# A change to a kernel

A Trainium2 kernel in Tile. Each change is traced through the code before it is run; then its result is given, and at the end why.

## The inputs

From the reference program:

~~~python
D_MODEL = 1024
BATCH = 1
SEQ = 1024
DEPTH = 1
SB_HEADS = 8
SB_HEAD_DIM = 64
SB_WIDTH = SB_HEADS * SB_HEAD_DIM
Q_BLOCK = 128
HG_HEADS = 4
HG_KEY_DIM = 128
HG_VAL_DIM = 128
HG_KEY_WIDTH = HG_HEADS * HG_KEY_DIM
HG_WIDTH = HG_HEADS * HG_VAL_DIM
HG_CHUNK = 64
MIX_WIDTH = SB_WIDTH + HG_WIDTH
FFN_HIDDEN = -(-8 * D_MODEL // (3 * 256)) * 256
IN_SIZES = (SB_WIDTH, SB_WIDTH, SB_WIDTH, HG_KEY_WIDTH, HG_KEY_WIDTH,
            HG_WIDTH, HG_WIDTH, D_MODEL, D_MODEL)
IN_WIDTH = sum(IN_SIZES)
EPS = 1e-6
kernel_name = "stickbreaking_hgrn2_gated_hybrid_block"
_drawn_inputs = setup_inputs
def setup_inputs(seed: int = 0) -> dict:
    key = jax.random.key(seed)
    ks = jax.random.split(key, 13)
    n = jax.random.normal
    f32 = jnp.float32
    return {
        "x": n(ks[0], (BATCH, SEQ, D_MODEL), f32),
        "norm1_g": 1.0 + 0.02 * n(ks[1], (DEPTH, D_MODEL), f32),
        "w_in": n(ks[2], (DEPTH, D_MODEL, IN_WIDTH), f32) * D_MODEL ** -0.5,
        "q_norm_g": 1.0 + 0.02 * n(ks[3], (DEPTH, SB_HEAD_DIM), f32),
        "k_norm_g": 1.0 + 0.02 * n(ks[4], (DEPTH, SB_HEAD_DIM), f32),
        "lb_table": 0.5 * n(ks[5], (DEPTH + 1, HG_KEY_WIDTH), f32),
        "hg_norm_g": 1.0 + 0.02 * n(ks[6], (DEPTH, HG_VAL_DIM), f32),
        "w_branch": n(ks[7], (DEPTH, MIX_WIDTH, D_MODEL), f32) * SB_WIDTH ** -0.5,
        "w_out": n(ks[8], (DEPTH, D_MODEL, D_MODEL), f32) * D_MODEL ** -0.5,
        "norm2_g": 1.0 + 0.02 * n(ks[9], (DEPTH, D_MODEL), f32),
        "w_ffn_gate": n(ks[10], (DEPTH, D_MODEL, FFN_HIDDEN), f32) * D_MODEL ** -0.5,
        "w_ffn_up": n(ks[11], (DEPTH, D_MODEL, FFN_HIDDEN), f32) * D_MODEL ** -0.5,
        "w_ffn_down": n(ks[12], (DEPTH, FFN_HIDDEN, D_MODEL), f32) * FFN_HIDDEN ** -0.5,
    }
def setup_inputs(seed=0):
    import zlib
    import numpy as np
    out = dict(_drawn_inputs(seed))
    spreads = {}
    factors = {'norm1_g': 3.997,
     'q_norm_g': 23.23,
     'k_norm_g': 32.13,
     'lb_table': 2.899,
     'hg_norm_g': 8.0,
     'norm2_g': 12.999}
    for name, (base, spread) in spreads.items():
        noise = np.random.default_rng([zlib.crc32(name.encode()), seed]).standard_normal(out[name].shape)
        drawn = base * np.exp(spread * noise) if base else spread * noise
        out[name] = __import__('jax').numpy.asarray(drawn.astype(out[name].dtype))
    for name, factor in factors.items():
        out[name] = (out[name] * factor).astype(out[name].dtype)
    return out
~~~

## The kernel

This version passes the check below. Parts that the changes do not touch are left out, as marked.

~~~python
from contextlib import ExitStack
import concourse.bass as bass
import concourse.tile as tile
from concourse import mybir
from concourse._compat import with_exitstack
from concourse.masks import make_identity
F32 = mybir.dt.float32
F32R = mybir.dt.float32r
I8 = mybir.dt.int8
U8 = mybir.dt.uint8
AF = mybir.ActivationFunctionType
ALU = mybir.AluOpType
PSUM = bass.MemoryType.PSUM
DRAM = bass.MemoryType.DRAM
P = 128
S = 1024
D = 1024
KT = D // P
HALF = 512
NFT = 22
NP = NFT // 2
EPS = 1e-6
NEG = -float(2.0**100)
LEVELS = [64, 32, 16, 8, 4, 2, 1]
GROUP = 3
ORDER = [1, 6, 2, 5, 7, 4, 3]
NGATE = 10
NT = 9
NA = 8
V_N1, V_N2, V_Q, V_K, V_HG, V_LB = 0, 8, 16, 17, 18, 19
V_W = 27
@with_exitstack
def hybrid_block(ctx: ExitStack, tc, xT, wi, wb, wo, wg, wu, wd, vec, outT):
    nc = tc.nc
    nc.scalar.preload_act_table_set("natural_log_exp_and_others")
    const = ctx.enter_context(tc.tile_pool(name="const", bufs=1))
    wpool = ctx.enter_context(tc.tile_pool(name="wpool", bufs=4))
    psum_st = ExitStack()
    psum = psum_st.enter_context(tc.tile_pool(name="psum", bufs=2, space=PSUM))
    dpool = ctx.enter_context(tc.tile_pool(name="dpool", bufs=1, space=DRAM))
    def bank(tag, bufs):
        return psum.tile([P, 512], F32, tag=tag, bufs=bufs, name=tag)
    def pj():
        return bank("pj", 2)
    def pz():
        return bank("z", 3)
    def pm():
        return bank("ms", 3)
    vt = const.tile([P, V_W], F32, name="vt")
    nc.sync.dma_start(vt, vec)
    def load_w(src, pool=None):
        t = (pool or wpool).tile([P, 1024], F32, tag="w", bufs=2, name="w32")
        nc.sync.dma_start(t, src)
        return t
    def split(src, pool=None, hi_eng="act", tags=("oh", "ol")):
        pool = pool or wpool
        hi = pool.tile([P, 512], F32R, tag=tags[0], name=tags[0])
        lo = pool.tile([P, 512], F32R, tag=tags[1], name=tags[1])
        if hi_eng == "pool":
            nc.gpsimd.tensor_scalar(hi, src, 1.0, 0.0, op0=ALU.mult, op1=ALU.add)
        else:
            nc.scalar.copy(hi, src)
        nc.vector.tensor_tensor(lo, src, hi.bitcast(F32), op=ALU.subtract)
        return hi, lo
    def get_w(src, hi_eng="act"):
        t = load_w(src)
        return [split(t[:, 512 * i:512 * i + 512], hi_eng=hi_eng) for i in range(2)]
    c1 = ExitStack()
    const1 = c1.enter_context(tc.tile_pool(name="const1", bufs=1, side="right"))
    ident = const1.tile([P, P], F32, name="ident")
    make_identity(nc, ident)
    ident_r = const1.tile([P, P], F32R, name="ident_r")
    nc.vector.tensor_copy(ident_r, ident)
    ones_r = const.tile([P, P], F32R, name="ones_r")
    bones_r = const1.tile([P, P], F32R, name="bones_r")
    mask_r = const1.tile([P, P], F32R, name="mask_r")
    eps_t = const.tile([P, 1], F32, name="eps_t")
    one_t = const.tile([P, 1], F32, name="one_t")
    qg = const.tile([P, 1], F32, name="qg")
    lb = const.tile([P, 4], F32, name="lb")
    omlb = const.tile([P, 4], F32, name="omlb")
    nomlb = const.tile([P, 4], F32, name="nomlb")
    lvl_mask = []
    nc.vector.memset(eps_t, EPS)
    nc.vector.memset(one_t, 1.0)
    with tc.tile_pool(name="setup", bufs=1) as sp:
        t = sp.tile([P, P], F32, tag="t", name="t")
        nc.vector.memset(t, 1.0)
        nc.vector.tensor_copy(ones_r, t)
        t2 = sp.tile([P, P], F32, tag="t2", name="t2")
        nc.vector.memset(t2, 0.0)
        nc.vector.memset(t2[0:64, 0:64], 1.0)
        nc.vector.memset(t2[64:128, 64:128], 1.0)
        nc.vector.tensor_copy(bones_r, t2)
        t3 = sp.tile([P, P], F32, tag="t3", name="t3")
        nc.gpsimd.memset(t3, NEG)
        nc.gpsimd.affine_select(
            out=t3, in_=t3, pattern=[[1, P]], compare_op=ALU.is_ge, fill=0.0,
            base=0, channel_multiplier=-1)
        nc.vector.tensor_copy(mask_r, t3)
        for m in LEVELS:
            mk = const1.tile([P, 4, 64 // m, m], I8, name=f"mk{m}")
            nc.gpsimd.memset(mk, 1.0)
            nc.gpsimd.affine_select(
                out=mk, in_=mk, pattern=[[0, 4], [-2 * m, 64 // m], [0, m]],
                compare_op=ALU.is_ge, fill=0.0, base=0, channel_multiplier=1)
            nc.gpsimd.affine_select(
                out=mk, in_=mk, pattern=[[0, 4], [2 * m, 64 // m], [0, m]],
                compare_op=ALU.is_ge, fill=0.0, base=m - 1, channel_multiplier=-1)
# ... lines 110 to 112 left out
        mx = sp.tile([P, 4], F32, tag="mx", name="mx")
        e0 = sp.tile([P, 4], F32, tag="e0", name="e0")
        e1 = sp.tile([P, 4], F32, tag="e1", name="e1")
# ... lines 116 to 125 left out
    def hs(h):
        return slice(h * HALF, (h + 1) * HALF)
    def mm3(out, w, kts, a, h, first=True, last=True):
        n = len(kts)
        for i, (kw, ka) in enumerate(kts):
            hi, lo = w[kw // 4]
            ws = slice(kw % 4 * P, (kw % 4 + 1) * P)
            nc.tensor.matmul(out, hi[:, ws], a[ka][0][:, hs(h)], start=first and i == 0, stop=False)
            nc.tensor.matmul(out, hi[:, ws], a[ka][1][:, hs(h)], start=False, stop=False)
            nc.tensor.matmul(out, lo[:, ws], a[ka][0][:, hs(h)], start=False,
                             stop=last and i == n - 1)
    full = [(k, k) for k in range(KT)]
    def rstd_of(dst, ss, n):
        nc.scalar.activation(dst, ss, AF.Ln, bias=eps_t, scale=1.0 / n)
        nc.scalar.activation(dst, dst, AF.Exp, scale=-0.5)
    def block_norm(src, gcol, dst, tmp):
        for h in range(2):
            ss = pm()
            for k in range(KT):
                sq = tmp.tile([P, HALF], F32, tag="sq", name="sq")
                sh = tmp.tile([P, HALF], F32R, tag="sqh", name="sqh")
                sl = tmp.tile([P, HALF], F32R, tag="sql", name="sql")
                nc.scalar.activation(sq, src[k][:, hs(h)], AF.Square)
                nc.gpsimd.tensor_scalar(sh, sq, 1.0, 0.0, op0=ALU.mult, op1=ALU.add)
                nc.vector.tensor_tensor(sl, sq, sh.bitcast(F32), op=ALU.subtract)
                nc.tensor.matmul(ss, ones_r, sh, start=k == 0, stop=False)
                nc.tensor.matmul(ss, ones_r, sl, start=False, stop=k == KT - 1)
            r = tmp.tile([P, HALF], F32, tag="rs", name="rs")
            rstd_of(r, ss, D)
            for k in range(KT):
                y = tmp.tile([P, HALF], F32, tag="sq", name="y")
                nc.vector.scalar_tensor_tensor(
                    y, src[k][:, hs(h)], vt[:, gcol + k:gcol + k + 1], r,
                    op0=ALU.mult, op1=ALU.mult)
                hi, lo = dst[k]
                nc.scalar.copy(hi[:, hs(h)], y)
                nc.vector.tensor_tensor(lo[:, hs(h)], y, hi[:, hs(h)].bitcast(F32),
                                        op=ALU.subtract)
    def a_set(pool):
        return [(pool.tile([P, S], F32R, name=f"ah{k}"), pool.tile([P, S], F32R, name=f"al{k}"))
                for k in range(KT)]
    o_d = [dpool.tile([P, S], F32, name=f"o_d{i}") for i in range(KT)]
    sig_d = [dpool.tile([P, S], F32, name=f"sig_d{i}") for i in range(2 * KT)]
    act_d = [dpool.tile([P, 4 * HALF], F32, name=f"act_d{i}") for i in range(NP)]
    h_d = [dpool.tile([P, S], F32, name=f"h_d{i}") for i in range(KT)]
    xst = ExitStack()
    xn = a_set(xst.enter_context(tc.tile_pool(name="xnp", bufs=1)))
    with tc.tile_pool(name="prep", bufs=1) as pp, tc.tile_pool(name="prept", bufs=3) as pt:
        x32 = [pp.tile([P, S], F32, name=f"x32_{k}") for k in range(KT)]
        for h in range(2):
            for k in range(KT):
                nc.sync.dma_start(x32[k][:, hs(h)], xT[k][:, hs(h)])
        block_norm(x32, V_N1, xn, pt)
    with ExitStack() as st1:
        stk = st1.enter_context(tc.tile_pool(name="stk", bufs=1))
        att = st1.enter_context(tc.tile_pool(name="att", bufs=3))
        hgp = st1.enter_context(tc.tile_pool(name="hgp", bufs=1))
        def sigmoid_parts(x, tmp, tag):
            a = tmp(tag)
            nc.scalar.activation(a, x, AF.Abs)
            nc.scalar.activation(a, a, AF.Exp, scale=-1.0)
            nc.scalar.activation(a, a, AF.Ln, bias=one_t)
            nc.vector.scalar_tensor_tensor(a, x, 0.0, a, op0=ALU.min, op1=ALU.subtract)
            nc.scalar.activation(a, a, AF.Exp)
            return a
        def proj(col):
            w = get_w(wi[col], "pool")
            for h in range(2):
                ps = pj()
                mm3(ps, w, full, xn, h)
                yield h, ps
        def att_in(j, out):
            nat = {}
            for nm, col, g in (("q", j, qg), ("k", 4 + j, vt[:, V_K:V_K + 1])):
                hi = stk.tile([P, S], F32R, tag="h" + nm, name="nat_hi")
                lo = stk.tile([P, S], F32R, tag="l" + nm, name="nat_lo")
                nat[nm] = (hi, lo)
                for h, ps in proj(col):
                    x = att.tile([P, HALF], F32, tag="aa", bufs=NA, name="qx")
                    nc.scalar.copy(x, ps)
                    sq = att.tile([P, HALF], F32, tag="aa", bufs=NA, name="qsq")
                    nc.scalar.activation(sq, x, AF.Square)
                    sh = att.tile([P, HALF], F32R, tag="th", bufs=2, name="qsh")
                    sl = att.tile([P, HALF], F32R, tag="tl", bufs=2, name="qsl")
                    nc.gpsimd.tensor_scalar(sh, sq, 1.0, 0.0, op0=ALU.mult, op1=ALU.add)
                    nc.vector.tensor_tensor(sl, sq, sh.bitcast(F32), op=ALU.subtract)
                    ss = pm()
                    nc.tensor.matmul(ss, bones_r, sh, start=True, stop=False)
                    nc.tensor.matmul(ss, bones_r, sl, start=False, stop=True)
                    rstd_of(sq, ss, 64)
                    nc.vector.scalar_tensor_tensor(x, x, g, sq, op0=ALU.mult, op1=ALU.mult)
                    nc.scalar.copy(hi[:, hs(h)], x)
                    nc.vector.tensor_tensor(lo[:, hs(h)], x, hi[:, hs(h)].bitcast(F32),
                                            op=ALU.subtract)
                    yield
            vx = stk.tile([P, S], F32, tag="vx", name="vx")
            for h, ps in proj(8 + j):
                nc.scalar.copy(vx[:, hs(h)], ps)
                yield
            out["nat"], out["vx"] = nat, vx
        def att_stack(data):
            nat = data["nat"]
            qs = [stk.tile([P, S], F32R, tag=f"qs{e}", name=f"qs{e}") for e in range(2)]
            ks = [[stk.tile([P, S], F32R, tag=f"ks{e}{i}", name=f"ks{e}{i}")
                   for i in range(2)] for e in range(2)]
            for e in range(2):
                for i in range(2):
                    nc.sync.dma_start(qs[e][64 * i:64 * i + 64].bitcast(F32),
                                      nat["q"][i][64 * e:64 * e + 64].bitcast(F32))
                for i in range(2):
                    for d in range(2):
# ... lines 237 to 239 left out
            vv = stk.tile([P, 8, 4, 64], F32R, tag="vv", name="vv")
# ... lines 241 to 251 left out
        def attention(j, data):
            qs, ks, vv = data["qs"], data["ks"], data["vv"]
            for sb in range(4):
                ot = att.tile([P, 256], F32, tag="ot", bufs=2, name="ot")
                for e in range(2):
                    wt = {}
                    for tb in (2 * sb, 2 * sb + 1):
# ... lines 259 to 261 left out
                        for c0, c1 in spans:
# ... lines 263 to 271 left out
                            a = att.tile([P, 512], F32, tag="aa", bufs=NA, name="aa")[:, :w]
# ... lines 273 to 276 left out
                            c = att.tile([P, 512], F32, tag="aa", bufs=NA, name="cc")[:, :w]
# ... lines 278 to 282 left out
                            y = att.tile([P, 512], F32, tag="ww", bufs=5, name="ww")[:, :w]
# ... lines 284 to 288 left out
                    for p in range(sb + 1):
# ... lines 290 to 299 left out
                        th = att.tile([P, 512], F32R, tag="th", bufs=2, name="th")
                        tl = att.tile([P, 512], F32R, tag="tl", bufs=2, name="tl")
# ... lines 302 to 313 left out
                    tmp = att.tile([P, 256], F32, tag="pvt", bufs=1, name="pvt")
# ... lines 315 to 318 left out
        def tl(tag, shape=(P, HALF), dt=F32, bufs=1):
            if tuple(shape) == (P, HALF) and tag[0] != "x":
                return hgp.tile(list(shape), dt, tag="t", bufs=NT, name=tag)
            return hgp.tile(list(shape), dt, tag=tag, bufs=bufs, name=tag)
        def hg_in(hd, xs, names):
            for nm in names:
                for h, ps in proj({"q": 12, "f": 16, "i": 20, "g": 24}[nm] + hd):
                    x = tl("x" + nm, bufs=2)
                    nc.scalar.copy(x, ps)
                    xs[nm, h] = x
                    yield
        def hgrn(hd, xs):
# ... lines 331 to 333 left out
            for h in range(2):
# ... lines 335 to 439 left out
                yield step
        def gate(i, tmp):
            for h, ps in proj(28 + i):
                x = tmp("xf", bufs=2)
                nc.scalar.copy(x, ps)
                s = sigmoid_parts(x, tmp, "sg")
                nc.sync.dma_start(sig_d[i][:, hs(h)], s)
                yield
        def chain(gens, n):
            for g in gens:
                for _ in g:
                    yield 1.0 / n
        def run(gens):
            prog = [0.0] * len(gens)
            live = set(range(len(gens)))
            while live:
                i = min(live, key=lambda k: prog[k])
                try:
                    prog[i] += next(gens[i])
                except StopIteration:
                    live.discard(i)
        pdat = [dict() for _ in range(4)]
        hdat = [dict() for _ in range(4)]
        run([chain([att_in(0, pdat[0]), hg_in(0, hdat[0], "fqi")], 12)])
        for u in range(4):
            att_stack(pdat[u])
            nxt = [hg_in(u, hdat[u], "g")]
            if u < 3:
                nxt += [att_in(u + 1, pdat[u + 1]), hg_in(u + 1, hdat[u + 1], "fqi")]
                n = 14
            else:
                nxt += [gate(i, tl) for i in range(NGATE)]
                n = 2 + 2 * NGATE
            run([attention(u, pdat[u]), hgrn(u, hdat[u]), chain(nxt, n)])
    c1.close()
    st2 = ExitStack()
    op_ = st2.enter_context(tc.tile_pool(name="opool", bufs=1, side="right", reuse_waits="tile"))
    mt = st2.enter_context(tc.tile_pool(name="mt", bufs=2, side="right", reuse_waits="tile"))
    oo = []
    for k in range(KT):
        t = mt.tile([P, S], F32, tag="ld", bufs=2, name="o32")
        nc.sync.dma_start(t, o_d[k])
        hi = op_.tile([P, S], F32R, name=f"oh{k}")
        lo = op_.tile([P, S], F32R, name=f"ol{k}")
        nc.scalar.copy(hi, t)
        nc.vector.tensor_tensor(lo, t, hi.bitcast(F32), op=ALU.subtract)
        oo.append((hi, lo))
    for i in range(NGATE, 2 * KT):
        for _ in gate(i, lambda t, bufs=2: mt.tile([P, HALF], F32, tag=t, bufs=2, name=t)):
            pass
    xst.close()
    mst = ExitStack()
    mx = a_set(mst.enter_context(tc.tile_pool(name="mxp", bufs=1, reuse_waits="tile")))
    for i in range(KT):
        w = get_w(wb[i])
        s0 = mt.tile([P, S], F32, tag="s0", bufs=1, name="s0")
        s1 = mt.tile([P, S], F32, tag="s1", bufs=1, name="s1")
        nc.sync.dma_start(s0, sig_d[i])
        nc.sync.dma_start(s1, sig_d[KT + i])
        for h in range(2):
            y0, y1 = pj(), pz()
            mm3(y0, w, full[:4], oo, h)
            mm3(y1, w, full[4:], oo, h)
            t0 = mt.tile([P, HALF], F32, tag="t0", name="t0")
            t1 = mt.tile([P, HALF], F32, tag="t1", name="t1")
            nc.vector.tensor_tensor(t0, y0, s0[:, hs(h)], op=ALU.mult)
            nc.vector.tensor_tensor(t1, y1, s1[:, hs(h)], op=ALU.mult)
            nc.vector.tensor_tensor(t0, t0, t1, op=ALU.add)
            nc.scalar.copy(mx[i][0][:, hs(h)], t0)
            nc.vector.tensor_tensor(mx[i][1][:, hs(h)], t0, mx[i][0][:, hs(h)].bitcast(F32),
                                    op=ALU.subtract)
    st2.close()
    fst = ExitStack()
    fpool = fst.enter_context(tc.tile_pool(name="fpool", bufs=1, side="right", reuse_waits="tile"))
    fop = {p: [None] * 4 for p in ORDER}
    rr = [fpool.tile([P, HALF], F32, name=f"rr{h}") for h in range(2)]
    def b_ops(blk, make):
        b11, b12, b21, b22 = blk
        make(1, b11)
        make(2, b21)
        make(3, b22)
        nc.vector.tensor_tensor(b22, b22, b12, op=ALU.subtract)
        make(7, b22)
        nc.vector.tensor_tensor(b12, b12, b11, op=ALU.subtract)
        make(5, b12)
        nc.gpsimd.tensor_tensor(b11, b22, b11, op=ALU.add)
        make(6, b11)
        nc.gpsimd.tensor_tensor(b21, b21, b11, op=ALU.subtract)
        make(4, b21)
    with tc.tile_pool(name="wot", bufs=4, reuse_waits="tile") as ot_:
        ss = [pm(), pm()]
        for i in range(4):
            blk = {}
            for e in range(2):
                k = i + 4 * e
                w = get_w(wo[k])
                for h in range(2):
                    xx = ot_.tile([P, HALF], F32, tag="xx", bufs=3, name="xx")
                    nc.sync.dma_start(xx, xT[k][:, hs(h)])
                    ps = pj()
                    mm3(ps, w, full, mx, h)
                    nc.vector.tensor_tensor(xx, ps, xx, op=ALU.add)
                    nc.sync.dma_start(h_d[k][:, hs(h)], xx)
                    y = ot_.tile([P, HALF], F32, tag="yy", name="yy")
                    nc.gpsimd.tensor_scalar(y, xx, vt[:, V_N2 + k:V_N2 + k + 1], None,
                                            op0=ALU.mult)
                    blk[e, h] = y
                    sq = ot_.tile([P, HALF], F32, tag="xx", bufs=3, name="sq")
                    nc.scalar.activation(sq, xx, AF.Square)
                    sh, sl = split(sq)
                    nc.tensor.matmul(ss[h], ones_r, sh, start=i == 0 and e == 0, stop=False)
                    nc.tensor.matmul(ss[h], ones_r, sl, start=False, stop=i == 3 and e == 1)
            def make(p, src):
                hi = fpool.tile([P, HALF], F32R, name=f"fh{p}_{i}")
                lo = fpool.tile([P, HALF], F32R, name=f"fl{p}_{i}")
                nc.scalar.copy(hi, src)
                nc.vector.tensor_tensor(lo, src, hi.bitcast(F32), op=ALU.subtract)
                fop[p][i] = (hi, lo)
            b_ops((blk[0, 0], blk[0, 1], blk[1, 0], blk[1, 1]), make)
        for h in range(2):
            rstd_of(rr[h], ss[h], D)
    mst.close()
    psum_st.close()
    psum2 = ctx.enter_context(tc.tile_pool(name="psum2", bufs=8, space=PSUM, reuse_waits="tile"))
    def fb():
        return psum2.tile([P, 512], F32, tag="f", name="f")
    def a_ops(pool, a11, a12, a21, a22):
        ops = {1: split(a11, pool)}
        s2 = pool.tile([P, 512], F32, tag="s2", bufs=2, name="s2")
        nc.gpsimd.tensor_tensor(a21, a11, a21, op=ALU.subtract)
        nc.gpsimd.tensor_tensor(s2, a22, a21, op=ALU.subtract)
        ops[6] = split(s2, pool)
        ops[2] = split(a12, pool)
        nc.gpsimd.tensor_tensor(a11, s2, a11, op=ALU.add)
        ops[5] = split(a11, pool)
        ops[7] = split(a21, pool)
        ops[4] = split(a22, pool)
        nc.gpsimd.tensor_tensor(a12, a12, s2, op=ALU.subtract)
        ops[3] = split(a12, pool)
        return ops
    def prod(out, a, bl, start):
        n = len(bl)
        for k in range(n):
            ws = slice(k * P, (k + 1) * P)
            nc.tensor.matmul(out, a[0][:, ws], bl[k][0], start=start and k == 0, stop=False, skip_group_check=True)
            nc.tensor.matmul(out, a[0][:, ws], bl[k][1], start=False, stop=False, skip_group_check=True)
            nc.tensor.matmul(out, a[1][:, ws], bl[k][0], start=False, stop=k == n - 1, skip_group_check=True)
    with ExitStack() as sta:
        wA = sta.enter_context(tc.tile_pool(name="wA", bufs=4, reuse_waits="tile"))
        fa = sta.enter_context(tc.tile_pool(name="fa", bufs=2, reuse_waits="tile"))
        def winograd(pool, src, p, c):
            ta, tb = load_w(src[p], pool), load_w(src[p + NP], pool)
            a = a_ops(pool, ta[:, :512], ta[:, 512:], tb[:, :512], tb[:, 512:])
            x, y, z = fb(), fb(), fb()
            p1 = fa.tile([P, HALF], F32, tag="p1", name="p1")
            prod(x, a[1], fop[1], True)
            nc.scalar.copy(p1, x)
            prod(y, a[6], fop[6], True)
            nc.vector.tensor_tensor(c[:, 1], y, p1, op=ALU.add)
            prod(x, a[2], fop[2], False)
            prod(z, a[5], fop[5], True)
            prod(y, a[7], fop[7], False)
            nc.vector.tensor_tensor(c[:, 3], y, p1, op=ALU.add)
            nc.vector.tensor_tensor(c[:, 3], z, c[:, 3], op=ALU.add)
            prod(y, a[4], fop[4], False)
            nc.vector.tensor_tensor(c[:, 2], y, p1, op=ALU.add)
            prod(z, a[3], fop[3], False)
            nc.vector.tensor_tensor(c[:, 1], z, c[:, 1], op=ALU.add)
            return x
        for p in range(NP):
            g = fa.tile([P, 4, HALF], F32, tag="g", name="g")
            x = winograd(wpool, wg, p, g)
            nc.vector.tensor_tensor(g[:, 0], x, rr[0], op=ALU.mult)
            for b in range(1, 4):
                nc.gpsimd.tensor_tensor(g[:, b], g[:, b], rr[b % 2], op=ALU.mult)
            nc.scalar.activation(g, g, AF.Silu)
            for b in range(4):
                nc.gpsimd.tensor_tensor(g[:, b], g[:, b], rr[b % 2], op=ALU.mult)
            c = fa.tile([P, 4, HALF], F32, tag="c", name="c")
            x = winograd(wA, wu, p, c)
            nc.vector.tensor_tensor(c[:, 0], x, g[:, 0], op=ALU.mult)
            for b in range(1, 4):
                nc.vector.tensor_tensor(c[:, b], c[:, b], g[:, b], op=ALU.mult)
            nc.sync.dma_start(act_d[p], c.rearrange("p b t -> p (b t)"))
    fst.close()
    wB = ctx.enter_context(tc.tile_pool(name="wB", bufs=3 * GROUP, reuse_waits="tile"))
    fB = ctx.enter_context(tc.tile_pool(name="fB", bufs=1, reuse_waits="tile"))
    hb = [fB.tile([P, S], F32, name=f"hb{k}") for k in range(KT)]
    acc1 = [fB.tile([P, HALF], F32, name=f"acc{d}") for d in range(4)]
    for g0 in range(0, NP, GROUP):
        ps_ = list(range(g0, min(g0 + GROUP, NP)))
        A, B = {o: {} for o in ORDER}, {o: {} for o in ORDER}
        raw = {}
        for p in ps_:
            ta = wB.tile([P, 1024], F32, tag="w", bufs=2 * GROUP + 2, name="w32")
            tb = wB.tile([P, 1024], F32, tag="w", bufs=2 * GROUP + 2, name="w32")
            nc.sync.dma_start(ta, wd[p])
            nc.sync.dma_start(tb, wd[p + NP])
            c = fB.tile([P, 4, HALF], F32, tag="c", bufs=GROUP + 1, name="c")
            nc.sync.dma_start(c.rearrange("p b t -> p (b t)"), act_d[p])
            raw[p] = (ta, tb, c)
        if g0 == 0:
            for k in range(KT):
                nc.sync.dma_start(hb[k], h_d[k])
        s2 = {}
        for o in ORDER:
            for p in ps_:
# ... lines 647 to 651 left out
                elif o == 6:
                    s2[p] = wB.tile([P, 512], F32, tag="s2", bufs=GROUP, name="s2")
                    t3 = wB.tile([P, 512], F32, tag="t3", bufs=GROUP, name="t3")
# ... lines 655 to 680 left out
        last = ps_[-1] == NP - 1
        X, Y, Z = {}, {}, {}
        def step(o, bank, start):
            for d in range(4):
                if start:
                    bank[d] = fb()
                for p in ps_:
                    hi, lo = A[o][p]
                    ws = slice(d * P, (d + 1) * P)
                    bh, bl = B[o][p]
                    nc.tensor.matmul(bank[d], hi[:, ws], bh, start=start and p == ps_[0],
                                     stop=False, skip_group_check=True)
                    nc.tensor.matmul(bank[d], hi[:, ws], bl, start=False, stop=False, skip_group_check=True)
                    nc.tensor.matmul(bank[d], lo[:, ws], bh, start=False,
                                     stop=p == ps_[-1], skip_group_check=True)
        def add(dst, src):
            nc.vector.tensor_tensor(dst, src, dst, op=ALU.add)
        step(1, X, True)
        for d in range(4):
            if g0 == 0:
                nc.vector.tensor_copy(acc1[d], X[d])
            else:
                add(acc1[d], X[d])
        if last:
            for d in range(4):
                for k, h in ((d, 1), (d + 4, 0), (d + 4, 1)):
                    nc.gpsimd.tensor_tensor(hb[k][:, hs(h)], hb[k][:, hs(h)], acc1[d], op=ALU.add)
        step(6, Y, True)
        for d in range(4):
            add(hb[d][:, hs(1)], Y[d])
        step(2, X, False)
        for d in range(4):
            add(hb[d][:, hs(0)], X[d])
            if last:
                nc.sync.dma_start(outT[d][:, hs(0)], hb[d][:, hs(0)])
        step(5, Z, True)
        for d in range(4):
            add(hb[d + 4][:, hs(1)], Z[d])
        step(7, Y, False)
        for d in range(4):
            add(hb[d + 4][:, hs(1)], Y[d])
            if last:
                nc.sync.dma_start(outT[d + 4][:, hs(1)], hb[d + 4][:, hs(1)])
        step(4, Y, False)
        for d in range(4):
            add(hb[d + 4][:, hs(0)], Y[d])
            if last:
                nc.sync.dma_start(outT[d + 4][:, hs(0)], hb[d + 4][:, hs(0)])
        step(3, Z, False)
        for d in range(4):
            add(hb[d][:, hs(1)], Z[d])
            if last:
                nc.sync.dma_start(outT[d][:, hs(1)], hb[d][:, hs(1)])
def _layout(inputs):
    import numpy as np
    def tiles(w):
        w = np.asarray(w)[0]
        k, n = w.shape
        return np.ascontiguousarray(
            w.reshape(k // P, P, n // P, P).transpose(2, 1, 0, 3)).reshape(n // P, P, k)
    g = {k: np.asarray(v) for k, v in inputs.items()}
    col = lambda v: np.ascontiguousarray(v.reshape(-1, P).T)
    vec = np.concatenate([
        col(g["norm1_g"][0]), col(g["norm2_g"][0]),
        np.concatenate([g["q_norm_g"][0]] * 2)[:, None],
        np.concatenate([g["k_norm_g"][0]] * 2)[:, None],
        g["hg_norm_g"][0][:, None], col(g["lb_table"][0]), col(g["lb_table"][1])], axis=1)
    return {
        "xT": np.ascontiguousarray(g["x"][0].T).reshape(KT, P, S),
        "wi": tiles(g["w_in"]), "wb": tiles(g["w_branch"]), "wo": tiles(g["w_out"]),
        "wg": tiles(g["w_ffn_gate"]), "wu": tiles(g["w_ffn_up"]),
        "wd": np.ascontiguousarray(g["w_ffn_down"][0]).reshape(NFT, P, D),
        "vec": np.ascontiguousarray(vec),
    }
def build(arrays):
    import concourse.bacc as bacc
    nc = bacc.Bacc("TRN2", target_bir_lowering=False, num_devices=1,
                   dynamic_dma_scratch_size=1024)
    args = [nc.dram_tensor(k, v.shape, F32, kind="ExternalInput").ap() for k, v in arrays.items()]
    args.append(nc.dram_tensor("outT", (KT, P, S), F32, kind="ExternalOutput").ap())
    with tile.TileContext(nc) as tc:
        hybrid_block(tc, *args)
    return nc
def kernel(**inputs):
    import numpy as np
    from concourse.bass_utils import run_bass_kernel_spmd
    arrays = _layout(inputs)
    nc = build(arrays)
    r = run_bass_kernel_spmd(nc, [arrays], core_ids=[0])
    out = np.asarray(r.results[0]["outT"]).reshape(D, S)
    return np.ascontiguousarray(out.T).reshape(1, S, D)
~~~

## The check

Each version is built for the chip and then run in the instruction-level simulator with its race detector on. The run must end, and the outputs must be finite and agree with the reference within bounds. A version can fail by a data race, a semaphore race, a deadlock, NaN or inf, wrong values, a read of memory that it has not written, or a refusal by the build. The simulator fills memory that was never written with NaN and refuses most reads of bytes that still belong to an earlier tile. Tile gives a tile its slot at its first write; tiles of one tag take their slots in the order in which the code first writes them, while other ready work may be reordered; a deadlock over slots is found when the kernel is built. The race detector takes semaphore waits and drains, with what follows from them, as order. Queue order serves between TensorE's matmuls and transposes, except in the row-tile case below; on another engine it does not order a compute instruction's write after an earlier compute instruction's read, whatever the distance. It also counts as data races, when nothing orders them, two engines on one PSUM bank and 32-partition quadrant, reads included; two matmuls from different row tiles of one tiling mode into one bank and quadrant; and two Pool instructions in which different Q7 cores both read or both write the same 16 partitions, the cores being counted from each operand's start partition. A wait on an engine's compute instruction covers its earlier compute instructions. Most reads of SBUF or PSUM bytes last written under another tensor's name are refused, padding included.

## Change 1, to the kernel above

~~~diff
--- before.py
+++ after.py
@@ -68,9 +68,7 @@
     c1 = ExitStack()
     const1 = c1.enter_context(tc.tile_pool(name="const1", bufs=1, side="right"))
     ident = const1.tile([P, P], F32, name="ident")
-    make_identity(nc, ident)
     ident_r = const1.tile([P, P], F32R, name="ident_r")
-    nc.vector.tensor_copy(ident_r, ident)
     ones_r = const.tile([P, P], F32R, name="ones_r")
     bones_r = const1.tile([P, P], F32R, name="bones_r")
     mask_r = const1.tile([P, P], F32R, name="mask_r")
@@ -83,16 +81,15 @@
     lvl_mask = []
     nc.vector.memset(eps_t, EPS)
     nc.vector.memset(one_t, 1.0)
-    with tc.tile_pool(name="setup", bufs=1) as sp:
-        t = sp.tile([P, P], F32, tag="t", name="t")
-        nc.vector.memset(t, 1.0)
-        nc.vector.tensor_copy(ones_r, t)
+    def setup(sp):
+        make_identity(nc, ident)
+        nc.vector.tensor_copy(ident_r, ident)
         t2 = sp.tile([P, P], F32, tag="t2", name="t2")
         nc.vector.memset(t2, 0.0)
         nc.vector.memset(t2[0:64, 0:64], 1.0)
         nc.vector.memset(t2[64:128, 64:128], 1.0)
         nc.vector.tensor_copy(bones_r, t2)
-        t3 = sp.tile([P, P], F32, tag="t3", name="t3")
+        t3 = sp.tile([P, P], F32, tag="t2", name="t3")
         nc.gpsimd.memset(t3, NEG)
         nc.gpsimd.affine_select(
             out=t3, in_=t3, pattern=[[1, P]], compare_op=ALU.is_ge, fill=0.0,
@@ -138,29 +135,6 @@
     def rstd_of(dst, ss, n):
         nc.scalar.activation(dst, ss, AF.Ln, bias=eps_t, scale=1.0 / n)
         nc.scalar.activation(dst, dst, AF.Exp, scale=-0.5)
-    def block_norm(src, gcol, dst, tmp):
-        for h in range(2):
-            ss = pm()
-            for k in range(KT):
-                sq = tmp.tile([P, HALF], F32, tag="sq", name="sq")
-                sh = tmp.tile([P, HALF], F32R, tag="sqh", name="sqh")
-                sl = tmp.tile([P, HALF], F32R, tag="sql", name="sql")
-                nc.scalar.activation(sq, src[k][:, hs(h)], AF.Square)
-                nc.gpsimd.tensor_scalar(sh, sq, 1.0, 0.0, op0=ALU.mult, op1=ALU.add)
-                nc.vector.tensor_tensor(sl, sq, sh.bitcast(F32), op=ALU.subtract)
-                nc.tensor.matmul(ss, ones_r, sh, start=k == 0, stop=False)
-                nc.tensor.matmul(ss, ones_r, sl, start=False, stop=k == KT - 1)
-            r = tmp.tile([P, HALF], F32, tag="rs", name="rs")
-            rstd_of(r, ss, D)
-            for k in range(KT):
-                y = tmp.tile([P, HALF], F32, tag="sq", name="y")
-                nc.vector.scalar_tensor_tensor(
-                    y, src[k][:, hs(h)], vt[:, gcol + k:gcol + k + 1], r,
-                    op0=ALU.mult, op1=ALU.mult)
-                hi, lo = dst[k]
-                nc.scalar.copy(hi[:, hs(h)], y)
-                nc.vector.tensor_tensor(lo[:, hs(h)], y, hi[:, hs(h)].bitcast(F32),
-                                        op=ALU.subtract)
     def a_set(pool):
         return [(pool.tile([P, S], F32R, name=f"ah{k}"), pool.tile([P, S], F32R, name=f"al{k}"))
                 for k in range(KT)]
@@ -170,16 +144,52 @@
     h_d = [dpool.tile([P, S], F32, name=f"h_d{i}") for i in range(KT)]
     xst = ExitStack()
     xn = a_set(xst.enter_context(tc.tile_pool(name="xnp", bufs=1)))
-    with tc.tile_pool(name="prep", bufs=1) as pp, tc.tile_pool(name="prept", bufs=3) as pt:
-        x32 = [pp.tile([P, S], F32, name=f"x32_{k}") for k in range(KT)]
-        for h in range(2):
-            for k in range(KT):
-                nc.sync.dma_start(x32[k][:, hs(h)], xT[k][:, hs(h)])
-        block_norm(x32, V_N1, xn, pt)
+    wfirst = []
+    pre = ExitStack()
+    pp = pre.enter_context(tc.tile_pool(name="prep", bufs=1))
+    pt = pre.enter_context(tc.tile_pool(name="prept", bufs=3))
+    ones = pp.tile([P, P], F32, name="ones")
+    nc.vector.memset(ones, 1.0)
+    nc.vector.tensor_copy(ones_r, ones)
+    x32 = [pp.tile([P, S], F32, name=f"x32_{k}") for k in range(KT)]
+    for h in range(2):
+        for k in range(KT):
+            nc.sync.dma_start(x32[k][:, hs(h)], xT[k][:, hs(h)])
+        if h == 0:
+            raw = [load_w(wi[c]) for c in (0, 4)]
+    for h in range(2):
+        acc = pt.tile([P, HALF], F32, tag="acc", name="acc")
+        for k in range(KT):
+            if k == 0:
+                nc.scalar.activation(acc, x32[k][:, hs(h)], AF.Square)
+            else:
+                sq = pt.tile([P, HALF], F32, tag="sq", name="sq")
+                nc.scalar.activation(sq, x32[k][:, hs(h)], AF.Square)
+                nc.vector.tensor_tensor(acc, acc, sq, op=ALU.add)
+        ss = pm()
+        nc.tensor.matmul(ss, ones, acc, start=True, stop=True)
+        rstd_of(acc, ss, D)
+        if h == 0:
+            for t in raw:
+                wfirst.append([split(t[:, 512 * i:512 * i + 512], hi_eng="pool") for i in range(2)])
+        for k in range(KT):
+            y = pt.tile([P, HALF], F32, tag="sq", name="y")
+            g = vt[:, V_N1 + k:V_N1 + k + 1]
+            if k in (2, 5, 7):
+                nc.gpsimd.tensor_scalar(y, x32[k][:, hs(h)], g, None, op0=ALU.mult)
+                nc.gpsimd.tensor_tensor(y, y, acc, op=ALU.mult)
+            else:
+                nc.vector.scalar_tensor_tensor(y, x32[k][:, hs(h)], g, acc, op0=ALU.mult,
+                                               op1=ALU.mult)
+            hi, lo = xn[k]
+            nc.scalar.copy(hi[:, hs(h)], y)
+            nc.vector.tensor_tensor(lo[:, hs(h)], y, hi[:, hs(h)].bitcast(F32), op=ALU.subtract)
+    setup(pp)
+    pre.close()
     with ExitStack() as st1:
-        stk = st1.enter_context(tc.tile_pool(name="stk", bufs=1))
-        att = st1.enter_context(tc.tile_pool(name="att", bufs=3))
-        hgp = st1.enter_context(tc.tile_pool(name="hgp", bufs=1))
+        stk = st1.enter_context(tc.tile_pool(name="stk", bufs=1, reuse_waits="tile"))
+        att = st1.enter_context(tc.tile_pool(name="att", bufs=3, reuse_waits="tile"))
+        hgp = st1.enter_context(tc.tile_pool(name="hgp", bufs=1, reuse_waits="tile"))
         def sigmoid_parts(x, tmp, tag):
             a = tmp(tag)
             nc.scalar.activation(a, x, AF.Abs)
@@ -194,30 +204,40 @@
                 ps = pj()
                 mm3(ps, w, full, xn, h)
                 yield h, ps
+        def qk_half(x, g, hi, lo, h):
+            sq = att.tile([P, HALF], F32, tag="aa", bufs=NA, name="qsq")
+            nc.scalar.activation(sq, x, AF.Square)
+            sh = att.tile([P, HALF], F32R, tag="th", bufs=2, name="qsh")
+            sl = att.tile([P, HALF], F32R, tag="tl", bufs=2, name="qsl")
+            nc.gpsimd.tensor_scalar(sh, sq, 1.0, 0.0, op0=ALU.mult, op1=ALU.add)
+            nc.vector.tensor_tensor(sl, sq, sh.bitcast(F32), op=ALU.subtract)
+            ss = pm()
+            nc.tensor.matmul(ss, bones_r, sh, start=True, stop=False)
+            nc.tensor.matmul(ss, bones_r, sl, start=False, stop=True)
+            rstd_of(sq, ss, 64)
+            nc.vector.scalar_tensor_tensor(x, x, g, sq, op0=ALU.mult, op1=ALU.mult)
+            nc.scalar.copy(hi[:, hs(h)], x)
+            nc.vector.tensor_tensor(lo[:, hs(h)], x, hi[:, hs(h)].bitcast(F32), op=ALU.subtract)
         def att_in(j, out):
-            nat = {}
-            for nm, col, g in (("q", j, qg), ("k", 4 + j, vt[:, V_K:V_K + 1])):
-                hi = stk.tile([P, S], F32R, tag="h" + nm, name="nat_hi")
-                lo = stk.tile([P, S], F32R, tag="l" + nm, name="nat_lo")
-                nat[nm] = (hi, lo)
-                for h, ps in proj(col):
-                    x = att.tile([P, HALF], F32, tag="aa", bufs=NA, name="qx")
-                    nc.scalar.copy(x, ps)
-                    sq = att.tile([P, HALF], F32, tag="aa", bufs=NA, name="qsq")
-                    nc.scalar.activation(sq, x, AF.Square)
-                    sh = att.tile([P, HALF], F32R, tag="th", bufs=2, name="qsh")
-                    sl = att.tile([P, HALF], F32R, tag="tl", bufs=2, name="qsl")
-                    nc.gpsimd.tensor_scalar(sh, sq, 1.0, 0.0, op0=ALU.mult, op1=ALU.add)
-                    nc.vector.tensor_tensor(sl, sq, sh.bitcast(F32), op=ALU.subtract)
-                    ss = pm()
-                    nc.tensor.matmul(ss, bones_r, sh, start=True, stop=False)
-                    nc.tensor.matmul(ss, bones_r, sl, start=False, stop=True)
-                    rstd_of(sq, ss, 64)
-                    nc.vector.scalar_tensor_tensor(x, x, g, sq, op0=ALU.mult, op1=ALU.mult)
-                    nc.scalar.copy(hi[:, hs(h)], x)
-                    nc.vector.tensor_tensor(lo[:, hs(h)], x, hi[:, hs(h)].bitcast(F32),
-                                            op=ALU.subtract)
-                    yield
+            nat, gain = {}, {"q": qg, "k": vt[:, V_K:V_K + 1]}
+            for nm in "qk":
+                nat[nm] = (stk.tile([P, S], F32R, tag="h" + nm, name="nat_hi"),
+                           stk.tile([P, S], F32R, tag="l" + nm, name="nat_lo"))
+            if j == 0:
+                order = [(nm, h) for h in range(2) for nm in "qk"]
+                ws = dict(zip("qk", wfirst))
+            else:
+                order = [(nm, h) for nm in "qk" for h in range(2)]
+                ws = {}
+            for nm, h in order:
+                if nm not in ws:
+                    ws[nm] = get_w(wi[j if nm == "q" else 4 + j], "pool")
+                ps = pj()
+                mm3(ps, ws[nm], full, xn, h)
+                x = att.tile([P, HALF], F32, tag="aa", bufs=NA, name="qx")
+                nc.scalar.copy(x, ps)
+                qk_half(x, gain[nm], nat[nm][0], nat[nm][1], h)
+                yield
             vx = stk.tile([P, S], F32, tag="vx", name="vx")
             for h, ps in proj(8 + j):
                 nc.scalar.copy(vx[:, hs(h)], ps)
@@ -513,6 +533,8 @@
     fpool = fst.enter_context(tc.tile_pool(name="fpool", bufs=1, side="right", reuse_waits="tile"))
     fop = {p: [None] * 4 for p in ORDER}
     rr = [fpool.tile([P, HALF], F32, name=f"rr{h}") for h in range(2)]
+    def ft(dt, name):
+        return fpool.tile([P, HALF], dt, tag="f", bufs=56, name=name)
     def b_ops(blk, make):
         b11, b12, b21, b22 = blk
         make(1, b11)
@@ -530,28 +552,31 @@
         ss = [pm(), pm()]
         for i in range(4):
             blk = {}
+            def tmp(name):
+                if i < 3:
+                    return ft(F32, name)
+                return ot_.tile([P, HALF], F32, tag="x", bufs=7, name=name)
             for e in range(2):
                 k = i + 4 * e
                 w = get_w(wo[k])
                 for h in range(2):
-                    xx = ot_.tile([P, HALF], F32, tag="xx", bufs=3, name="xx")
+                    xx = tmp("xx")
                     nc.sync.dma_start(xx, xT[k][:, hs(h)])
                     ps = pj()
                     mm3(ps, w, full, mx, h)
                     nc.vector.tensor_tensor(xx, ps, xx, op=ALU.add)
                     nc.sync.dma_start(h_d[k][:, hs(h)], xx)
-                    y = ot_.tile([P, HALF], F32, tag="yy", name="yy")
+                    y = tmp("yy")
                     nc.gpsimd.tensor_scalar(y, xx, vt[:, V_N2 + k:V_N2 + k + 1], None,
                                             op0=ALU.mult)
                     blk[e, h] = y
-                    sq = ot_.tile([P, HALF], F32, tag="xx", bufs=3, name="sq")
+                    sq = tmp("sq")
                     nc.scalar.activation(sq, xx, AF.Square)
                     sh, sl = split(sq)
                     nc.tensor.matmul(ss[h], ones_r, sh, start=i == 0 and e == 0, stop=False)
                     nc.tensor.matmul(ss[h], ones_r, sl, start=False, stop=i == 3 and e == 1)
             def make(p, src):
-                hi = fpool.tile([P, HALF], F32R, name=f"fh{p}_{i}")
-                lo = fpool.tile([P, HALF], F32R, name=f"fl{p}_{i}")
+                hi, lo = ft(F32R, "fh"), ft(F32R, "fl")
                 nc.scalar.copy(hi, src)
                 nc.vector.tensor_tensor(lo, src, hi.bitcast(F32), op=ALU.subtract)
                 fop[p][i] = (hi, lo)
@@ -585,11 +610,12 @@
             nc.tensor.matmul(out, a[0][:, ws], bl[k][1], start=False, stop=False, skip_group_check=True)
             nc.tensor.matmul(out, a[1][:, ws], bl[k][0], start=False, stop=k == n - 1, skip_group_check=True)
     with ExitStack() as sta:
-        wA = sta.enter_context(tc.tile_pool(name="wA", bufs=4, reuse_waits="tile"))
+        wA = sta.enter_context(tc.tile_pool(name="wA", bufs=6, reuse_waits="tile"))
         fa = sta.enter_context(tc.tile_pool(name="fa", bufs=2, reuse_waits="tile"))
-        def winograd(pool, src, p, c):
+        def left(pool, src, p):
             ta, tb = load_w(src[p], pool), load_w(src[p + NP], pool)
-            a = a_ops(pool, ta[:, :512], ta[:, 512:], tb[:, :512], tb[:, 512:])
+            return a_ops(pool, ta[:, :512], ta[:, 512:], tb[:, :512], tb[:, 512:])
+        def winograd(a, c):
             x, y, z = fb(), fb(), fb()
             p1 = fa.tile([P, HALF], F32, tag="p1", name="p1")
             prod(x, a[1], fop[1], True)
@@ -606,17 +632,22 @@
             prod(z, a[3], fop[3], False)
             nc.vector.tensor_tensor(c[:, 1], z, c[:, 1], op=ALU.add)
             return x
+        ag = left(wpool, wg, 0)
         for p in range(NP):
-            g = fa.tile([P, 4, HALF], F32, tag="g", name="g")
-            x = winograd(wpool, wg, p, g)
+            g = fa.tile([P, 4, HALF], F32, tag="g", bufs=1, name="g")
+            au = left(wA, wu, p)
+            x = winograd(ag, g)
             nc.vector.tensor_tensor(g[:, 0], x, rr[0], op=ALU.mult)
             for b in range(1, 4):
                 nc.gpsimd.tensor_tensor(g[:, b], g[:, b], rr[b % 2], op=ALU.mult)
-            nc.scalar.activation(g, g, AF.Silu)
+            for b in range(4):
+                nc.scalar.activation(g[:, b], g[:, b], AF.Silu)
             for b in range(4):
                 nc.gpsimd.tensor_tensor(g[:, b], g[:, b], rr[b % 2], op=ALU.mult)
-            c = fa.tile([P, 4, HALF], F32, tag="c", name="c")
-            x = winograd(wA, wu, p, c)
+            c = fa.tile([P, 4, HALF], F32, tag="c", bufs=1, name="c")
+            if p + 1 < NP:
+                ag = left(wpool, wg, p + 1)
+            x = winograd(au, c)
             nc.vector.tensor_tensor(c[:, 0], x, g[:, 0], op=ALU.mult)
             for b in range(1, 4):
                 nc.vector.tensor_tensor(c[:, b], c[:, b], g[:, b], op=ALU.mult)
@@ -626,8 +657,7 @@
     fB = ctx.enter_context(tc.tile_pool(name="fB", bufs=1, reuse_waits="tile"))
     hb = [fB.tile([P, S], F32, name=f"hb{k}") for k in range(KT)]
     acc1 = [fB.tile([P, HALF], F32, name=f"acc{d}") for d in range(4)]
-    for g0 in range(0, NP, GROUP):
-        ps_ = list(range(g0, min(g0 + GROUP, NP)))
+    for g0, ps_ in ((0, [0, 1]), (2, [2, 3, 4]), (5, [5, 6, 7]), (8, [8, 9, 10])):
         A, B = {o: {} for o in ORDER}, {o: {} for o in ORDER}
         raw = {}
         for p in ps_:
@@ -699,12 +729,11 @@
         for d in range(4):
             if g0 == 0:
                 nc.vector.tensor_copy(acc1[d], X[d])
+            elif not last:
+                add(acc1[d], X[d])
             else:
-                add(acc1[d], X[d])
-        if last:
-            for d in range(4):
                 for k, h in ((d, 1), (d + 4, 0), (d + 4, 1)):
-                    nc.gpsimd.tensor_tensor(hb[k][:, hs(h)], hb[k][:, hs(h)], acc1[d], op=ALU.add)
+                    add(hb[k][:, hs(h)], X[d])
         step(6, Y, True)
         for d in range(4):
             add(hb[d][:, hs(1)], Y[d])
@@ -731,6 +760,10 @@
             add(hb[d][:, hs(1)], Z[d])
             if last:
                 nc.sync.dma_start(outT[d][:, hs(1)], hb[d][:, hs(1)])
+        if g0 == 5:
+            for d in range(4):
+                for k, h in ((d, 1), (d + 4, 0), (d + 4, 1)):
+                    nc.gpsimd.tensor_tensor(hb[k][:, hs(h)], hb[k][:, hs(h)], acc1[d], op=ALU.add)
 def _layout(inputs):
     import numpy as np
     def tiles(w):
~~~

### Trace

**Step 1. The hunks in order.**
- Setup: `make_identity`, `ident_r`, `bones_r`, `mask_r`, the masks and the `lb` work move into `setup(sp)`. `t3` shares tag "t2", and `ones_r` leaves.
- `block_norm` is removed.
- New norm: pools `prep` and `prept`, tile `ones` (F32), `acc`, one fp32 matmul per half, early loads `raw`, splits `wfirst`, Pool scaling for k in (2, 5, 7), then `setup(pp)` and `pre.close()`. `stk`, `att` and `hgp` get `reuse_waits="tile"`.
- `att_in`: new `qk_half`, new order for j == 0.
- `fpool`: one tag "f" with 56 slots also holds temporaries for i < 3; tag "x" with 7 slots serves i == 3.
- Gate/up: `wA` bufs 6, `g` and `c` bufs 1, `left` split from `winograd` and issued ahead, Silu per block.
- Down: groups [0,1], [2,3,4], [5,6,7], [8,9,10]; `acc1` added after g0 == 5, and the last group adds `X[d]` directly.

**Step 2. Setup's new place.** Do readers come before writers? `ones_r` is now written by `nc.vector.tensor_copy(ones_r, ones)` from `ones`, which is memset first. The norm reads only `ones`, `acc`, `vt` and `eps_t`; `eps_t` is memset at its old place and `vt` is loaded by DMA. `bones_r` is first read in `qk_half`, after `setup(pp)` in the code. `qg`, `lb` and the masks are also first used inside `st1`, after `setup(pp)`. The tiles that `setup` fills are created outside it. The name `mx` becomes local to `setup`, and the later `mx = a_set(...)` is a separate outer binding. Lines 110 to 112 and 116 to 125 are left out. Tag "t2" has one slot: `t3`'s first write waits for `tensor_copy(bones_r, t2)`, which depends on nothing of `t3`, so there is no cycle.

**Step 3. The norm's arithmetic and operands.** For h = 0, k = 0 the ScalarE writes `acc`; k = 1 to 7 write `sq` and VectorE adds in place. `matmul(ss, ones, acc, start=True, stop=True)` has 128 contraction rows and 512 fp32 columns, one bank, with F32 on both sides. Each output row is the sum over all 1024 features. `rstd_of(acc, ss, D)` overwrites `acc` after the matmul has read it, and that write-after-read crosses engines. Tile tracks the pair on `acc` and inserts the wait. The scale is 1/1024, as before.

For k = 2, `gpsimd.tensor_scalar(y, x32, g, None)` then `tensor_tensor(y, y, acc)` give x·g·r. All operands are in SBUF, which matters because the Trainium skill's GPSIMD page rules out PSUM there. Both start at partition 0, so each Q7 core stays with its own 16 partitions. `hi` and `lo` of each half are written in full for both h.

**Step 4. Early weights.** Do `raw` and `wfirst` fit their slots? `load_w` has two slots under "w" and `raw` takes both. The four splits fill "oh" and "ol" exactly, 4 of 4. The next `get_w` is in `proj(8)`: its load needs a "w" slot, freed once `raw` is split, and its splits need the q slots, freed by the (q, 1) matmuls. Those matmuls come earlier and need only `xn` and `pj`. With order (q,0), (k,0), (q,1), (k,1) the keys of `ws` match columns 0 and 4. For j = 1, q loads column 1 and k loads column 5, each once and used for two halves. Yields are 4 + 2 per `att_in`; with 6 from `hg_in` that matches n = 12. `x` is live through `qk_half` and "aa" has 8 slots.

**Step 5. Reused space under `stk`, `att`, `hgp`.** `pre.close()` follows the last reads of `x32` and of setup's temporaries in the code. With `reuse_waits="tile"` a new tile still has to wait for the earlier tiles under its bytes; later pools of this kernel use the same option. The printed new users, `nat_hi`, `nat_lo`, `qx`, `qsq`, `qsh` and `qsl`, are wholly written before they are read. The `nat` tiles are written per half, with both halves before `att_stack`. The bodies of `att_stack`, `attention` and `hgrn` are partly left out. The printed reads raise no stale bytes.

**Step 6. Tag "f", 56 slots.** Can persistent and temporary tiles starve each other? i = 0: 12 temporaries and 14 persistent, 26. i = 1: 14 held, at most 14 + 12 + 14 = 40 even without early release. i = 2: 28 held + 12 + 14 = 54. i = 3: 42 held and 14 more make 56, after i = 2's temporaries are freed. A strict rotation would run onto a held tile: tile 68 would land on slot 12, a live `fh`. Slots come from a free pool rather than a rotation, so any freed temporary serves.

The last 14 need nothing released beyond i = 0 to 2's temporaries, whose readers are all earlier. For i = 3, tag "x" peaks at three older `yy` plus xx, yy and sq, 6 of 7. At `b_ops` four `yy` remain. The closure `tmp` is called in the same trip, so its `i` is right.

**Step 7. Ahead-of-time `left`.** Seven splits go into 4 slots (`wpool`) or 6 (`wA`), in order 1, 6, 2, 5, 7, 4, 3. `winograd` consumes 1, 6, 2, 5, 7, 4, 3, the same order. Split 7 of `ag` waits for product 1, which needs only split 1, `fop[1]` and a bank. First trip: `ag` fills four slots, `au` fills six; the `ag` products run and free slots, then the `au` products. Does placing `au`'s blocked seventh split before `ag`'s products make a cycle? It waits on `au` product 1, which waits only for the "f" banks in order: three for `ag`, three for `au`, 6 of 8. Nothing in `ag` waits on `au`, in separate pools.

The first four splits of `left(wpool, wg, p + 1)` wait on `ag(p)`, all earlier; its splits 7, 4 and 3 wait on `ag(p + 1)`'s own products 1, 6 and 2, as in the first trip. At p = 10 no further `ag` is made. `g` with one slot: `g(p+1)` waits for the products of `c(p)` with `g(p)`, which need only `au(p)`. `c(p+1)` waits for `c(p)`'s DMA. No ring closes. Space: `wA` gains 8 KiB, `fa` loses 16 KiB, so the phase shrinks.

**Step 8. Silu and banks.** Per-block Silu covers the same four blocks. `x` is accumulated with product 2 before it is read as block 0, unchanged; `p1` copies product 1 first.

**Step 9. Down groups.** The union of groups is 0 to 10, each once, at most GROUP = 3. `last` holds for [8, 9, 10] only. At g0 = 0 `acc1` is copied from `X`; at 2 and 5 it is added; at the end of g0 = 5 it goes to (d,1), (d+4,0), (d+4,1). In the last group `X[d]` goes to the same three places before `step(2, X, False)` extends the bank. So product 1 enters each block once for all eleven p. `add` reads one PSUM input and one SBUF input, which is legal. Each output DMA comes after its block's final add. "w" has 8 slots: 4 used by group 0, so group 1's six wait for some of those. "c": 2 + 3 over 4 slots, waiting on group 0. Lines 647 to 651 and 655 to 680 are left out.

**Step 10. Weighing.** No step ended in a fault. The riskiest new access is the reuse of tag "f" for temporaries among permanent operands; the count 42 + 14 = 56, with `if i < 3` sending the last temporaries elsewhere, closes it. The forecast is that this version builds, ends and agrees with the reference.

Verdict before the run: it passes the check (chance of passing: 80 in 100).

### Result

The version passed the check.

## Why change 1 passed

A near version read memory that it had not written, or went out of bounds:

~~~text
RuntimeError: Attempt to read data for sbuf tensor ident_72 (id: 7) accessed memory that's uninitialized
~~~

From that version to this one:

~~~diff
--- before.py
+++ after.py
@@ -70,5 +70,4 @@
     ident = const1.tile([P, P], F32, name="ident")
     ident_r = const1.tile([P, P], F32R, name="ident_r")
-    nc.vector.tensor_copy(ident_r, ident)
     ones_r = const.tile([P, P], F32R, name="ones_r")
     bones_r = const1.tile([P, P], F32R, name="bones_r")
@@ -495,6 +494,6 @@
     c1.close()
     st2 = ExitStack()
-    op_ = st2.enter_context(tc.tile_pool(name="opool", bufs=1, side="right"))
-    mt = st2.enter_context(tc.tile_pool(name="mt", bufs=2, side="right"))
+    op_ = st2.enter_context(tc.tile_pool(name="opool", bufs=1, side="right", reuse_waits="tile"))
+    mt = st2.enter_context(tc.tile_pool(name="mt", bufs=2, side="right", reuse_waits="tile"))
     oo = []
     for k in range(KT):
@@ -532,5 +531,5 @@
     st2.close()
     fst = ExitStack()
-    fpool = fst.enter_context(tc.tile_pool(name="fpool", bufs=1, side="right"))
+    fpool = fst.enter_context(tc.tile_pool(name="fpool", bufs=1, side="right", reuse_waits="tile"))
     fop = {p: [None] * 4 for p in ORDER}
     rr = [fpool.tile([P, HALF], F32, name=f"rr{h}") for h in range(2)]
~~~

The easiest break is the move of `make_identity` into `setup(sp)`, which now runs only at `setup(pp)`, after the whole norm. Any read of `ident` written earlier in the code then has no writer ahead of it.

The near version kept `nc.vector.tensor_copy(ident_r, ident)` directly below the two tile lines. Its message says that a read of `ident_72` met uninitialized memory. The only `ident` line by which the two versions differ is that copy, so it is almost certainly the reader, although the message names no instruction.

The rule comes from the check: a version can fail by a read of memory that it has not written. Tile orders a read after writes that precede it in the code; a write traced later supplies nothing.

In the passing version the one printed copy is inside `setup`, after `make_identity(nc, ident)`. In the kernel before the change, `make_identity` stood before the copy and protected it.

`ones`, which the norm needs early, is also written early: it is memset before its matmul, and `ones_r` is copied from it. `bones_r` is printed as read only in `qk_half`, called after `setup(pp)`. The uses of `ident` in left-out lines are not shown.

On a chip. No chip run of this version is shown, and a pass in the simulator leaves that open.

The trace in hindsight. The forecast was right. Step 2 asked the deciding question, whether readers come before writers, but checked `ones_r`, `bones_r`, `qg`, `lb` and the masks and never `ident` or `ident_r`, the pair that failed in the near version.

Step 2 is false in "The tiles that `setup` fills are created outside it": `t2`, `t3` and each `mk{m}` are created inside it. Its "The norm reads only `ones`, `acc`, `vt` and `eps_t`" is too narrow as well: the norm also reads `x32`, `sq`, `ss`, `y` and `hi`, though `setup` writes none of these.

The recounts hold: 26, 40 and 54 slots, then 42 + 14 = 56; 6 of 7 in tag "x"; +8 KiB against −16 KiB.

Steps 2, 5 and 9 rested partly on left-out lines. The pass settles for the simulator the doubts over reused space, tag "f" and the `left` order.

To carry over. When initialization is moved later into a helper, list every tile it writes and confirm that no read of one, a derived copy included, still stands before the call.
